# A change to a kernel

A Trainium2 kernel in Tile. Each change is traced through the code before it is run; then its result is given, and at the end why.

## The inputs

From the reference program:

~~~python
D_MODEL = 2048
BATCH = 1
SEQ = 256
DEPTH = 1
N_MIXERS = 3
N_HEADS = 16
HEAD_DIM = D_MODEL // N_HEADS
D_FF = 4 * D_MODEL
CONV_WIDTH = 31
MOBA_BLOCK = 256
MOBA_TOPK = 3
MOBA_Q_CHUNK = 16
FOX_Q_BLOCK = 128
NORM_EPS = 1e-6
NEG_INF = -1e30
LAYER_MIXERS = tuple(i % N_MIXERS for i in range(DEPTH))
N_CONV = LAYER_MIXERS.count(0)
N_MOBA = LAYER_MIXERS.count(1)
N_FOX = LAYER_MIXERS.count(2)
kernel_name = 'hybrid_conv_moba_fox_decoder'
_drawn_inputs = setup_inputs
def setup_inputs(seed: int = 0) -> dict:
    key = jax.random.key(seed)
    ks = iter(jax.random.split(key, 32))
    d = D_MODEL
    sd = d ** -0.5
    return {
        'x': _normal(next(ks), (BATCH, SEQ, d), 1.0),
        'c': _normal(next(ks), (BATCH, d), 1.0),
        'norm1_g': 1.0 + _normal(next(ks), (DEPTH, d), 0.02),
        'norm2_g': 1.0 + _normal(next(ks), (DEPTH, d), 0.02),
        'mod_w': _normal(next(ks), (DEPTH, d, 6 * d), 0.5 * sd),
        'mod_b': _normal(next(ks), (DEPTH, 6 * d), 0.02),
        'mlp_w1': _normal(next(ks), (DEPTH, d, D_FF), sd),
        'mlp_w2': _normal(next(ks), (DEPTH, D_FF, d), D_FF ** -0.5),
        'conv_w_in': _normal(next(ks), (N_CONV, d, 2 * d), sd),
        'conv_b_in': _normal(next(ks), (N_CONV, 2 * d), 0.02),
        'conv_dw_w': _normal(next(ks), (N_CONV, CONV_WIDTH, d), CONV_WIDTH ** -0.5),
        'conv_dw_b': _normal(next(ks), (N_CONV, d), 0.02),
        'conv_ln_g': 1.0 + _normal(next(ks), (N_CONV, d), 0.02),
        'conv_ln_b': _normal(next(ks), (N_CONV, d), 0.02),
        'conv_w_out': _normal(next(ks), (N_CONV, d, d), sd),
        'conv_b_out': _normal(next(ks), (N_CONV, d), 0.02),
        'moba_w_qkv': _normal(next(ks), (N_MOBA, d, 3 * d), sd),
        'moba_q_g': 1.0 + _normal(next(ks), (N_MOBA, HEAD_DIM), 0.02),
        'moba_k_g': 1.0 + _normal(next(ks), (N_MOBA, HEAD_DIM), 0.02),
        'moba_w_o': _normal(next(ks), (N_MOBA, d, d), sd),
        'fox_w_in': _normal(next(ks), (N_FOX, d, 4 * d + N_HEADS), sd),
        'fox_b_f': 2.0 + _normal(next(ks), (N_FOX, N_HEADS), 0.5),
        'fox_q_g': 1.0 + _normal(next(ks), (N_FOX, HEAD_DIM), 0.02),
        'fox_k_g': 1.0 + _normal(next(ks), (N_FOX, HEAD_DIM), 0.02),
        'fox_w_o': _normal(next(ks), (N_FOX, d, d), sd),
    }
def setup_inputs(seed=0):
    import zlib
    import numpy as np
    out = dict(_drawn_inputs(seed))
    spreads = {}
    factors = {'norm1_g': 4.607,
     'norm2_g': 3.335,
     'conv_b_in': 4.783,
     'conv_ln_g': 4.246,
     'conv_ln_b': 4.767,
     'conv_b_out': 2.942,
     'conv_dw_b': 7.004}
    for name, (base, spread) in spreads.items():
        noise = np.random.default_rng([zlib.crc32(name.encode()), seed]).standard_normal(out[name].shape)
        drawn = base * np.exp(spread * noise) if base else spread * noise
        out[name] = jnp.asarray(drawn.astype(out[name].dtype))
    for name, factor in factors.items():
        out[name] = (out[name] * factor).astype(out[name].dtype)
    return out
~~~

## The kernel

This version passes the check below. Parts that the changes do not touch are left out, as marked.

~~~python
from contextlib import ExitStack
from itertools import chain
import concourse.bass as bass
import concourse.tile as tile
from concourse import mybir
from concourse._compat import with_exitstack
F32 = mybir.dt.float32
F32R = mybir.dt.float32r
AF = mybir.ActivationFunctionType
ALU = mybir.AluOpType
PSUM = bass.MemoryType.PSUM
P = 128
T = 256
D = 2048
KT = D // P
FF = 4 * D
QUARTERS = FF // D
# ... lines 18 to 29 left out
SH1, SC1, G1, SH2, SC2, G2 = range(6)
# ... lines 31 to 33 left out
COLS += [w * KT + k for w in (SH2, G2) for k in range(KT)]
# ... lines 35 to 37 left out
CONV_AT = {9: (0,), 10: (1,), 11: (2,), 12: (9,), 13: (10,), 14: (12,), 15: (14,)}
ADVANCE = {7: 24, 8: 34, 9: 34, 10: 34, 11: 34, 12: 32, 13: 37, 14: 99}
SHIFT = 2
COPY_AT = {8: 0, 9: 1, 10: 2, 11: 9, 12: 10, 13: 12}
PADDING = 960
UNSHIFTED = 7
LATE_IN = [0] * 8 + [4, 4, 4, 4, 4, 3, 2, 7]
LATE_OUT = [1, 1, 2, 2, 2, 2, 1, 1]
COLS_IN = 4
URGENT = 400
HELD = 8
EARLY_U = 5
UNSCALED = 2
# ... lines 51 to 60 stand in the diff
SLOTS = [(0, name) for name in "PRCAQB"] + [(1, "P"), (0, "U")] + [(1, name) for name in "RCAQBU"]
SUMS = {"R": "C", "Q": "A", "U": "B"}
PLACES = [[(10, (0, 0)), (19, (0, 1)), (28, (0, 2))]]
PLACES += [[(7, (c - 1, 3)), (14, (c, 0)), (21, (c, 1)), (28, (c, 2))] for c in range(1, CHUNKS - 1)]
PLACES[-1] += [(28, (CHUNKS - 2, 3))]
PLACES += [[(0, (CHUNKS - 1, n)) for n in range(4)]]
@with_exitstack
def conv_block(ctx: ExitStack, tc: tile.TileContext, x, vec, dwq, c_row, mod_r, mod_c, w_first, w_in, w_out, w1, w2, out):
    nc = tc.nc
    const = ctx.enter_context(tc.tile_pool(name="const", bufs=1))
    wts = ctx.enter_context(tc.tile_pool(name="wts", bufs=1))
    acts = ctx.enter_context(tc.tile_pool(name="acts", bufs=1))
    scratch = ctx.enter_context(tc.tile_pool(name="scratch", bufs=1, space=bass.MemoryType.DRAM))
    tmp = ctx.enter_context(tc.tile_pool(name="tmp", bufs=2))
    ps = ctx.enter_context(tc.tile_pool(name="ps", bufs=2, space=PSUM))
# ... lines 76 to 84 left out
    def col(name, j=0, n=1):
# ... lines 86 to 98 left out
    def clear_ends(ub):
        nc.gpsimd.memset(ub[:, 0:PAD], 0.0)
        nc.gpsimd.memset(ub[:, PAD + T :], 0.0)
    for ub in ubufs:
        clear_ends(ub)
    for i in range(2):
        p = ps.tile([P, 2, 2 * T], F32, name="mm", bufs=2)
        for n in range(2):
            at = 8 * i + 4 * n
            nc.tensor.matmul(p[:, n, :], ones[0:1, :], cond[0:1, at : at + 4, :], start=True, stop=True)
        nc.scalar.activation(cond[:, 8 * i : 8 * i + 8, :].rearrange("p k n -> p (k n)"), p.rearrange("p a b -> p (a b)"), AF.Silu)
    cb = cond.rearrange("p k n -> p (k n)")
# ... lines 111 to 116 stand in the diff
    warm = const.tile([P, 2], F32, name="warm")
    other = warm[:, 1:2]
    def table(func, after):
        nc.scalar.activation(warm[:, 0:1], after, func)
    table(AF.Abs_reciprocal_sqrt, cond[:, KT - 1, 0:1])
    def urgent():
        return tc.high_priority(offset=URGENT)
    HALF = KT // 2
    raw = {}
    parts = {}
    shown = {}
    order = []
# ... lines 129 to 131 left out
    def source(key):
# ... lines 133 to 135 left out
        if kind == "col":
# ... lines 137 to 143 left out
        if kind == "up":
            return w1[key[1], key[2], key[3]]
        if kind == "down":
# ... lines 147 to 152 left out
    def top_up():
        while todo and waiting[home(todo[0])] < room[home(todo[0])]:
            key = todo.pop(0)
# ... lines 156 to 161 left out
            elif tag == "x":
                raw[key] = x_pool.tile([P, KT, T], F32, name="x1")
            else:
                raw[key] = v2
                with tc.issue_after(state["load"].ins):
                    state["load"] = nc.sync.dma_start(dwq_sb, dwq)
            with tc.issue_after(state["load"].ins) if "load" in state else ExitStack():
                if key in SPLIT_LOADS or key[0] == "down" or key[0] == "up" and key[1:3] not in [(0, n) for n in range(4)]:
                    first_half = nc.sync.dma_start(raw[key][:, 0:HALF], source(key)[:, 0:HALF])
                    with tc.issue_after(first_half.ins):
                        state["load"] = nc.sync.dma_start(raw[key][:, HALF:], source(key)[:, HALF:])
                else:
                    state["load"] = nc.sync.dma_start(raw[key], source(key))
    def take(key):
        assert order[state["used"]] == key, (order[state["used"]], key)
# ... lines 177 to 179 left out
        return raw.pop(key)
    def split_w(key, engine):
        w = take(key)
        if key[:2] == ("up", 0) and key[2] < UNSCALED:
            shown[key] = w
        halves = []
        for h in range(2):
# ... lines 187 to 189 left out
            with tc.issue_after(state["silu"]) if key == ("out", 1, 1) else ExitStack():
                state["w_hi"] = nc.scalar.activation(hi, w[:, ks, :], AF.Copy).ins
            by = nc.vector if key == ("in", HELD, 0) and h == 0 else engine
            with tc.issue_after(state["e_end"]) if key[0] == "out" and engine is nc.vector else ExitStack():
                end = by.tensor_tensor(lo, w[:, ks, :], hi.bitcast(F32), op=ALU.subtract)
            if by is nc.gpsimd:
                state["pool"] = end.ins
            halves.append((hi, lo))
        parts[key] = halves
    def split_act(dst, src, on_act=True):
        if on_act:
            state["hi_end"] = nc.scalar.activation(dst[:, :, 0:T], src, AF.Copy).ins
        else:
            nc.vector.tensor_copy(dst[:, :, 0:T], src)
        state["lo_end"] = nc.vector.tensor_tensor(dst[:, :, T : 2 * T], src, dst[:, :, 0:T].bitcast(F32), op=ALU.subtract).ins
# ... lines 205 to 234 left out
    def turn(k2):
        b = two()
        nc.vector.transpose(b.rearrange("p a t -> p (a t)"), pair_of(xs, k2).rearrange("p a t -> p (a t)"))
        nc.sync.dma_start(turned[2 * k2 : 2 * k2 + 2].rearrange("k p t -> p k t"), b)
    last_on = {}
    def ordered(engine, op):
        with tc.issue_after(last_on[engine]) if engine in last_on else ExitStack():
            last_on[engine] = op().ins
    def on_dve_next(call, *args, **kw):
        ordered("dve", lambda: call(*args, **kw))
    def on_act_next(*args, **kw):
        ordered("act", lambda: nc.scalar.activation(*args, **kw))
    def flip(dst, src):
        on_dve_next(nc.vector.transpose, dst, src)
    def store_blocks(t, b):
        flat = scratch.tile([4, 32, 4, P], F32, name="flat", bufs=4)
        ordered("act", lambda: nc.scalar.dma_start(flat.rearrange("a i g m -> (a i) (g m)"), b))
        return flat
    def load_blocks(w, flat):
        ordered("act", lambda: nc.scalar.dma_start(w.rearrange("p (a m) -> p a m", a=4), flat.rearrange("a i g m -> (i g) a m")))
# ... lines 255 to 260 left out
    def u_high(dst, t, w):
        hi, _, src = views(dst, t, w)
        on_act_next(hi, src, AF.Copy)
    def u_low(dst, t, w):
        hi, lo, src = views(dst, t, w)
        on_dve_next(nc.vector.tensor_tensor, lo, src, hi.bitcast(F32), op=ALU.subtract)
    def new_u(chunk):
        if chunk == CHUNKS - 1:
            return mp.tile([P, 4, 2 * T], F32R, name="s", bufs=5)
        return mp.tile([P, 4, 2 * T], F32R, name="u2", bufs=2)
# ... lines 271 to 275 left out
    def combine(a, b, rest):
        a, b, *rest = [w.rearrange("p (k n) -> p k n", k=4) for w in (a, b, *rest)]
        for part in range(2):
# ... lines 279 to 285 left out
            nc.vector.tensor_tensor(b, a, block(0, 0), op=ALU.add)
# ... lines 287 to 289 left out
            keep("Q", a)
# ... lines 291 to 296 left out
    def quad_key(chunk, s, name):
        q, h = divmod(chunk, 2)
        return ("up", q, 4 * h + "ABPC".index(name), s)
    def left_of(name, k):
        if name in combos:
            return [combos[name][:, k, n : n + P] for n in (0, P)]
        t, kh = {"A": (0, 0), "B": (0, 1), "C": (1, 1), "P": (1, 0)}[name]
        at = HALF * kh + k
        return [hl[at // 2][:, at % 2, n : n + P] for n in (t * P, T + t * P)]
    def whole_of(name, k):
        return whole_u[:, k, :]
    def down_order(chunk):
        return (0, 1) if chunk == 0 else (1, 0)
    events = []
    for at, places in enumerate(PLACES):
        slots = [("slot", at + 1, name, s, a) for s, name in SLOTS for a in range(2)]
        done = 0
        for upto, (chunk, n) in places:
# ... lines 315 to 326 stand in the diff
            return []
        ev = events[j]
        if ev[0] == "down":
            _, chunk, n, c, a = ev
            return [("down", chunk // 2, 2 * n + chunk % 2, c)] if a == 0 else []
        keys = []
        if ev[4] == 0 and ev[2] in "ABC":
            keys.append(quad_key(ev[1], ev[3], ev[2]))
        return keys
    def needs_sum(j):
        if j < len(events) and events[j][0] == "slot" and events[j][2] in "RU" and events[j][4] == 0:
            return [quad_key(events[j][1], events[j][3], SUMS[events[j][2]])]
# ... lines 339 to 344 left out
    def script():
# ... lines 346 to 352 left out
        for j, ev in enumerate(events):
            if j + AHEAD < len(events):
                yield fresh(needs(j + AHEAD) + needs_sum(j + AHEAD + 1))
            yield at_event.get(ev, [])
    e_tiles = []
    def load_e(chunk, s):
        key = quad_key(chunk, s, "P")
        for a in range(2):
            ks = slice(a * HALF, (a + 1) * HALF)
            nc.gpsimd.dma_start(e_tiles[s][:, ks], source(key)[:, ks])
        for a in range(2):
            ks = slice(a * HALF, (a + 1) * HALF)
            nc.gpsimd.dma_start(e_tiles[s][:, ks], source(quad_key(chunk, s, "A"))[:, ks], accum_op=ALU.add)
    def weights_of(ev):
        ks = slice(ev[4] * HALF, (ev[4] + 1) * HALF)
        if ev[0] == "down":
            _, chunk, n, c, a = ev
            return raw_of(("down", chunk // 2, 2 * n + chunk % 2, c))[:, ks]
        _, chunk, name, s, a = ev
        if name in "PRU":
            return e_tiles[s][:, ks]
        return raw_of(quad_key(chunk, s, {"Q": "A"}.get(name, name)))[:, ks]
    def add_weights(ev):
        _, chunk, name, s, a = ev
        ks = slice(a * HALF, (a + 1) * HALF)
        total, other_one = e_tiles[s][:, ks], raw_of(quad_key(chunk, s, SUMS[name]))[:, ks]
        if name == "Q":
            on_dve_next(nc.vector.tensor_tensor, other_one, total, other_one, op=ALU.subtract)
        else:
            on_dve_next(nc.vector.tensor_tensor, total, total, other_one, op=ALU.add)
    def prepare(j):
        if j >= len(events):
            return
        ev = events[j]
        with urgent():
            w = weights_of(ev)
            whole = ev[0] == "slot" and ev[2] in NATIVE
            if not whole:
                hi = wts.tile([P, HALF, P], F32R, name="hi", bufs=6)
                lo = wts.tile([P, HALF, P], F32R, name="lo", bufs=6)
                on_act_next(hi, w, AF.Copy)
            if j + 1 < len(events) and events[j + 1][0] == "slot" and events[j + 1][2] in SUMS:
                add_weights(events[j + 1])
            if whole:
                parts[ev] = [w[:, 4 * kk : 4 * kk + 4, :].rearrange("p k n -> p (k n)") for kk in range(2)]
# ... lines 398 to 414 stand in the diff
        spare = ps.tile([P, 2, 2 * T], F32, name="mm", bufs=2)
        accs = [ps_two().rearrange("p a t -> p (a t)") for _ in range(2)]
        banks = {"A": whole[:, 0, :], "R": whole[:, 1, :], "P": accs[0], "U": accs[0], "Q": accs[1]}
        banks["B"], banks["C"] = [ps.tile([P, 512], F32, name=name, bufs=1) for name in ("small", "row")]
        sp, sa, s2, s4, b1, b2, b3 = room_two
        tasks = {}
        flats = []
        def at_tick(j, *fns):
            tasks.setdefault(j, []).extend(fns)
        jobs_down = [(chunk, n) for chunk in range(CHUNKS) for n in range(4)]
        def sums_of(job):
            chunk, n = job
            if job == jobs_down[-1]:
                return [(0, slice(0, 512), whole[:, 0, :])] + [(1, slice(h * T, h * T + T), accs[h][:, 0:T]) for h in range(2)]
            at = jobs_down.index(job) - (4 * CHUNKS - 6)
            p = whole if at > 0 and at % 2 else spare
            return [(t, slice(0, 512), p[:, t, :]) for t in range(2)]
        def y_at(n, t, cs):
            return y[:, t, 512 * n + cs.start : 512 * n + cs.stop]
        def preload(job):
            for t, cs, p in sums_of(job):
                on_act_next(p, y_at(job[1], t, cs), AF.Copy)
        def dve(*args, **kw):
            return lambda: on_dve_next(tt, *args, **kw)
        def turn(j, ticks, dst, t, b, w):
            stored, loaded, relu, high, low = ticks
            at_tick(j + stored, lambda: flats.append(store_blocks(t, b)))
            at_tick(j + loaded, lambda: load_blocks(w, flats.pop(0)))
            at_tick(j + relu, lambda: square_relu(w))
            at_tick(j + high, lambda: u_high(dst(), t, w))
            at_tick(j + low, lambda: u_low(dst(), t, w))
        def u_of(chunk, g):
            def tile_of():
                if u2[chunk][g] is None:
                    u2[chunk][g] = new_u(chunk)
                return u2[chunk][g]
            return tile_of
        def after_slot(j, chunk, name):
            def late(usual, at_end):
                return [usual if chunk < CHUNKS - 1 else at_end]
            if name == "U" and chunk < CHUNKS - 1:
                at_tick(j + 1, lambda: load_e(chunk + 1, 1))
            if name == "P":
                at_tick(j + 1, lambda: on_act_next(sp, banks["P"], AF.Copy))
            if name == "A":
# ... lines 460 to 477 stand in the diff
                for kk, w in enumerate(parts.pop(ev)):
                    if name in NATIVE:
                        state["three_end"] = nc.tensor.matmul(
                            banks[name], whole_of(name, 4 * s + 2 * a + kk), w, start=s == a == kk == 0, stop=s == a == kk == 1
                        )
                        continue
                    three(banks[name], left_of(name, 4 * s + 2 * a + kk), w, s == a == kk == 0, s == a == kk == 1)
            state["mm_end"] = state["three_end"]
            if s == a == 1:
                after_slot(j, chunk, name)
            if (name, s, a) == ("U", 0, 1) and chunk < CHUNKS - 1:
                at_tick(j + 1, lambda: load_e(chunk + 1, 0))
        def down(j, ev):
            _, chunk, n, c, a = ev
            job = (chunk, n)
            steps = [(4 * c + 2 * a + kk, w, r) for kk, w in enumerate(parts[ev]) for r in sums_of(job)]
            if job == jobs_down[-1]:
                if (c, a) != (down_order(chunk)[-1], 1):
                    return
                steps = [(4 * c + 2 * a + kk, w, r) for r in sums_of(job)
                         for c in down_order(chunk) for a in range(2) for kk, w in enumerate(parts["down", chunk, n, c, a])]
            with tc.issue_after(state["mm_end"].ins):
                for k, w, (t, cs, p) in steps:
                    m = u2[chunk][k // 4][:, k % 4, :]
                    three(p, [m[:, x : x + P] for x in (t * P, T + t * P)], [x[:, cs] for x in w],
                          chunk == 0 and k == 0, (k // 4, k % 4) == (down_order(chunk)[-1], 3), False)
            state["mm_end"] = state["three_end"]
            if (c, a) == (down_order(chunk)[-1], 1):
                after_down(j, job)
        def after_down(j, job):
            chunk, n = job
            at = jobs_down.index(job)
            if chunk < CHUNKS - 1:
                for t, cs, p in sums_of(job):
                    at_tick(j + 1, lambda t=t, cs=cs, p=p: on_act_next(y_at(n, t, cs), p, AF.Copy))
                ready = [at + 1] if at < 4 * CHUNKS - 6 else [at + 2]
            else:
                j += n == 0
                for t, cs, p in sums_of(job):
                    at_tick(j + 1, lambda t=t, cs=cs, p=p: finish_y(n, t, cs, p))
                ready = [at + 2]
            for nxt in ready:
                if nxt < len(jobs_down) and jobs_down[nxt][0]:
                    at_tick(j + 2, lambda nxt=nxt: preload(jobs_down[nxt]))
        def finish_y(n, t, cs, p):
# ... lines 523 to 531 stand in the diff
        for j, ev in enumerate(events):
            prepare(j + AHEAD)
            with urgent():
                for fn in tasks.pop(j, ()):
                    fn()
                for key in at_event.get(ev, []):
                    ordered("dve", lambda: mod_col(key[1]))
            if ev[0] == "slot":
# ... lines 540 to 556 stand in the diff
                    fn()
    row_ps = []
    pending = []
    def mod_chunk(nb, kg):
        w = take(("mod", nb, kg))
        group = next(g for g in GROUPS if nb in g)
        b = group.index(nb)
        begin, end = b == 0 and kg == 0, b == len(group) - 1 and kg == 3
        if begin:
            mod_finish()
            row_ps.append(ps.tile([P, 512], F32, name="row", bufs=1))
        for k in range(4):
            state["row_end"] = nc.tensor.matmul(
# ... lines 570 to 572 left out
        if end:
            r = tmp.tile([P, 512], F32, name="rowsb", bufs=1)
            with urgent(), tc.issue_after(state["hi_end"]):
                nc.scalar.activation(r, row_ps.pop(), AF.Copy)
            pending.append(([4 * nb for nb in group], 4, r))
    def shift_row(at, w):
        if at == 0:
            row_ps.append(ps.tile([P, 512], F32, name="row", bufs=1))
# ... lines 581 to 586 left out
    def fold_shift():
# ... lines 588 to 590 left out
        with urgent():
            nc.scalar.activation(r[:, 0 : n * P], row_ps.pop()[:, 0 : n * P], AF.Copy)
            for j in range(n):
                nc.tensor.matmul(p[:, j : j + 1], r[:, j * P : (j + 1) * P], col("pick", 0, 1), start=True, stop=True)
            nc.scalar.activation(shc, p[:, 0:n], AF.Copy)
    def mod_bias(at, n, src):
        cs = slice(at, at + n)
        which, k = divmod(at, KT)
        if which in amps:
            g = col("n1g" if which == SC1 else "n2g", k, n)
            nc.vector.tensor_tensor(src, src, col("modb", at, n), op=ALU.add)
            nc.vector.tensor_tensor(amps[which][:, k : k + n], src, g, op=ALU.mult)
        else:
            return nc.vector.tensor_tensor(modc[:, cs], src, col("modb", at, n), op=ALU.add)
    def mod_finish():
        while pending:
            ats, nj, r = pending.pop(0)
            n = len(ats)
            p = ps.tile([P, 512], F32, name="row", bufs=1)
            with urgent():
                for j in range(nj):
                    state["fold_end"] = nc.tensor.matmul(
                        p[:, n * j : n * j + n], r[:, j * P : (j + 1) * P], col("pick", 0, n), start=True, stop=True
                    )
                for b, at in enumerate(ats):
                    with tc.issue_after(state["lo_end"]) if "lo_end" in state else ExitStack():
                        mod_bias(at, nj, p[:, 0 : nj * n].rearrange("p (j n) -> p n j", n=n)[:, b, :])
    def mod_col_halves(at):
        w = take(("col", at))
        which, k = divmod(at, KT)
        accs = [modc[:, at : at + 1], other]
# ... lines 622 to 626 left out
        in_order(lambda: nc.vector.scalar_tensor_tensor(
            accs[0], accs[0], other, col("modb", at), op0=ALU.add, op1=ALU.add
        ))
        if which in amps:
            in_order(lambda: nc.vector.tensor_tensor(amps[which][:, k : k + 1], accs[0], col("n1g", k), op=ALU.mult))
    def mod_col(at):
        w = take(("col", at)).rearrange("p k n -> p (k n)")
        which, k = divmod(at, KT)
        acc = modc[:, at : at + 1]
        if which == SH2 and "cond" in state:
            n = HALF * P
            for half, total in zip(state["cond"], (acc, rest2[:, k : k + 1])):
# ... lines 639 to 641 left out
        with tc.issue_after(state["e_end"]) if "e_end" in state else ExitStack():
            nc.vector.scalar_tensor_tensor(w, w, 1.0, cb, op0=ALU.mult, op1=ALU.mult, accum_out=acc)
        if which in amps:
            return nc.vector.scalar_tensor_tensor(
                amps[which][:, k : k + 1], acc, col("modb", at), col("n1g", k), op0=ALU.add, op1=ALU.mult
# ... lines 647 to 655 left out
    def mcol(which, k):
        return modc[:, which * KT + k : which * KT + k + 1]
    def column_sum(p, tiles, first=True, last=True):
        for i, s in enumerate(tiles):
            nc.tensor.matmul(
                p, ones, s, start=first and i == 0, stop=last and i == len(tiles) - 1
            )
    def inverse_root(ms, src, scale, r, then=None):
# ... lines 664 to 670 left out
        nc.vector.scalar_tensor_tensor(ms, src, EPS / scale, q, op0=ALU.add, op1=ALU.mult)
        nc.vector.scalar_tensor_tensor(r, ms, 3.0 / scale, guess, op0=ALU.subtract, op1=ALU.mult)
        return r
    def rms_factor(total, ms, r, times=1):
        return inverse_root(ms, total, 1.0 / (times * D), r)
# ... lines 676 to 683 left out
    def spread(r):
        return r[:, None, :].to_broadcast([P, 2, T])
# ... lines 686 to 689 left out
    def scaled(k2, r):
        n = two()
        nc.vector.tensor_tensor(n, pair_of(xs, k2), spread(r), op=ALU.mult)
        return n
    def modulate(k2, n, sh, sc, h):
        for c in range(2):
            k = 2 * k2 + c
            nc.scalar.activation(h[:, c, :], n[:, c, :], AF.Identity, scale=amps[sc][:, k : k + 1], bias=mcol(sh, k))
        split_act(new_hl(k2), h)
    def squares(src, s=None):
        s = cp.tile([P, 4, T], F32, name="sq", bufs=1) if s is None else s
        nc.scalar.activation(s, src, AF.Square)
# ... lines 702 to 708 stand in the diff
        return job[0] == "up" and job[2] > 1
    quota = {("in", i): n for i, n in enumerate(LATE_IN)}
    quota.update({("out", i): LATE_OUT[i] for i in range(HALF)})
    after = {}
    for job in jobs:
        n = quota.get(job, 0)
# ... lines 715 to 724 stand in the diff
        return [("first", k) for k in ks]
    for k in range(KT):
        order += by_col(k) + held_w(k)
    order += [jobs[HELD] + (0,), ("vec", 0), jobs[HELD] + (1,)]
    parts_early = [("out", 1, 0)]
    for n, job in enumerate(jobs):
        if n >= HELD and n < len(jobs) - 1:
            order += [jobs[n + 1] + (c,) for c in range(2) if jobs[n + 1] + (c,) not in order]
        if n == len(jobs) - 1:
            plan = script()
            order += chain(*[next(plan) for _ in range(AHEAD)])
        if n == KT - 1:
            order += parts_early
        if job == ("out", 0):
            order += [("x", 0)]
        order += after[job]
    order += chain(*plan)
    def splits(job):
        for c in range(2):
            if job + (c,) in parts_early:
                continue
            on_pool = job[0] == "in" or job in POOLED
            with urgent():
                split_w(job + (c,), nc.gpsimd if on_pool else nc.vector)
    def evac(p, cs=slice(0, 2), out=None):
        t1 = two()[:, cs, :]
        t2 = two()[:, cs, :] if out is None else out
        nc.scalar.activation(t1, p[:, cs, T : 2 * T], AF.Copy)
        nc.vector.tensor_tensor(t2, p[:, cs, 0:T], t1, op=ALU.add)
# ... lines 754 to 777 left out
    for _ in range(2):
        p = ps.tile([P, 2, 2 * T], F32, name="mm", bufs=2)
        held += [pair(p[:, n, :]) for n in range(2)]
    held += [ps.tile([P, 2, T], F32, name="acc", bufs=2) for _ in range(2)]
    held += [pair(ps.tile([P, 512], F32, name=name, bufs=1)) for name in ("small", "row")]
    def in_order(op):
        with tc.issue_after(state["dve"].ins) if "dve" in state else ExitStack():
            state["dve"] = op()
    def first_mm(k, h):
        w = take(("first", k))
        with tc.issue_after(state["step_end"].ins) if k else ExitStack():
# ... lines 789 to 795 left out
    def take_col(at):
        if ("col", at) in SPLIT_LOADS:
# ... lines 798 to 804 left out
    for k in range(KT):
# ... lines 806 to 820 left out
        state["hi_end"] = nc.scalar.activation(hl[k // 2][:, c, 0:T], h, AF.Copy).ins
# ... lines 822 to 839 left out
    def tap_of(ct, j):
        return u[ct][:, j : j + T], col("dww", ct * TAPS + j)
    def tap(out, acc, ct, j):
        s, w = tap_of(ct, j)
        if j == 0:
            nc.vector.tensor_scalar(out, s, w, col("dwb", ct), op0=ALU.mult, op1=ALU.add)
        elif acc is None and ct < UNSHIFTED:
            nc.vector.tensor_scalar(out, s, w, None, op0=ALU.mult)
        elif acc is None:
            nc.vector.scalar_tensor_tensor(out, s, w, state["small"][:, T : 2 * T], op0=ALU.mult, op1=ALU.add)
        else:
            nc.vector.scalar_tensor_tensor(out, s, w, acc, op0=ALU.mult, op1=ALU.add)
    def join(out, acc, s):
        nc.vector.tensor_tensor(out, acc, s, op=ALU.add)
# ... lines 854 to 862 left out
    def stream():
        tail = iter(())
        for ct in on_dve:
            steps = conv_steps(ct)
            for _ in range((TAPS - 1) // 2):
# ... lines 868 to 871 left out
            for _ in tail:
                yield
            tail = steps
        for _ in tail:
            yield
    conv_taps = stream()
    def advance(n):
        for _ in range(n):
# ... lines 880 to 887 left out
    def add_shift(tiles, n):
        by = state["small"][:, None, T : 2 * T].to_broadcast([P, n, T])
        nc.vector.tensor_tensor(tiles, tiles, by, op=ALU.add)
    def sum_round(pairs, first=False, last=()):
        for n, tiles in enumerate(zip(*pairs)):
            for m, t in enumerate(tiles):
                g = 2 * n + m
                state["stats_end"] = nc.tensor.matmul(
                    state["small"][32 * g : 32 * g + 32, 0:T], ones[:, 0:32], t, start=first, stop=m in last,
# ... lines 897 to 901 left out
    def fold_stats(sums):
        st = ps.tile([P, 2, 2 * T], F32, name="mm", bufs=2)
        for n in range(2):
            nc.tensor.matmul(st[:, n, 0:T], col("fold", n * P, P), sums, start=True, stop=False)
        return st
    def add_stats(st, pairs, last):
        for n, (d, q) in enumerate(pairs):
            stop = last and n == len(pairs) - 1
# ... lines 910 to 912 left out
    def copy_wide(ct, both=True):
        wides[ct] = cp.tile([P, 4, T + 28], F32, name="wide", bufs=2)
        for q in range(4):
            for g in range(4):
                dst = wides[ct][32 * q : 32 * q + 32, g, :]
                src = u[ct][32 * g : 32 * g + 32, q : q + T + 28]
                if both and (g % 2 or (q, g) == (3, 2)):
                    state["copied"] = nc.vector.tensor_copy(dst, src).ins
# ... lines 921 to 923 left out
    def make_diag(ct):
        diags[ct] = cp.tile([P, 32, 32], F32, name="diag", bufs=2)
        at = PE_TILES.index(ct)
        with tc.issue_after(state["pool"]):
            nc.gpsimd.tensor_tensor(
                diags[ct],
                col("same", 0, 32)[:, None, :].to_broadcast([P, 32, 32]),
                dwq_sb[:, 32 * at : 32 * at + 32][:, :, None].to_broadcast([P, 32, 32]),
                op=ALU.mult,
            )
    def pe_conv(ct, sq=None):
        wide = wides.pop(ct)
        diag = diags.pop(ct)
        p = ps.tile([P, 2, 2 * T], F32, name="mm", bufs=2)[:, 0, 0:T] if sq is None else ps_two()[:, 0, :]
        if sq is not None:
            nc.tensor.matmul(p, col("ident", 0, P), state["shift"], start=True, stop=False)
# ... lines 940 to 945 left out
        with urgent():
            if ct == 14:
                nc.vector.scalar_tensor_tensor(cv(ct), p, col("dwb", ct), state["shift"], op0=ALU.add, op1=ALU.add)
            elif sq is None:
                nc.scalar.activation(cv(ct), p, AF.Identity, bias=col("dwb", ct))
            else:
                nc.vector.tensor_scalar(cv(ct), p, col("dwb", ct), None, op0=ALU.add)
                nc.scalar.activation(sq, p, AF.Square, bias=col("dwb", ct))
    def gate(i, t2):
        sg = two()[:, 0, :]
        state["sg"] = nc.scalar.activation(sg, t2[:, 1, :], AF.Sigmoid, bias=col("b_in", KT + i))
        u[i] = ubufs[i % len(ubufs)]
        nc.vector.scalar_tensor_tensor(
            u[i][:, PAD : PAD + T], t2[:, 0, :], col("b_in", i), sg, op0=ALU.add, op1=ALU.mult
# ... lines 960 to 965 left out
    with urgent():
        split_w(jobs[HELD] + (0,), nc.gpsimd)
        take(("vec", 0))
        with tc.issue_after(state["w_hi"]):
            gate(0, held[0])
        for i in range(1, 6):
            gate(i, held[i])
        with tc.issue_after(state["sg"].ins):
            split_w(jobs[HELD] + (1,), nc.gpsimd)
        with tc.issue_after(state["w_hi"]):
            gate(6, held[6])
        gate(7, held[7])
    advance(ADVANCE[HELD - 1])
    for n, job in enumerate(jobs):
        if n < HELD:
            continue
        for ct in CONV_AT.get(n, ()) + ((15,) if n == KT - 1 else ()):
            make_diag(ct)
# ... lines 984 to 991 stand in the diff
            with tc.issue_after(state["sg"].ins) if n == HELD else ExitStack():
                copy_wide(COPY_AT[n], False)
        if n == KT - 1:
            for key in parts_early:
                split_w(key, nc.gpsimd)
        kind, i = job[0], job[-1]
        if kind == "out" and i > 0:
            p = ps_two()
        elif not by_tokens(job):
            p = ps.tile([P, 2, 2 * T], F32, name="mm", bufs=2)
        if by_tokens(job) and i == 2:
            sums = ps.tile([P, 2, 2 * T], F32, name="mm", bufs=2)
        plain = kind == "up" and job[1] == 0 and i < UNSCALED
        if job == ("up", 0, 0):
            mm(p, 0, job + (0,), xa, range(SIDE))
            for at in range(2 * UNSCALED):
                shift_row(at, shown.pop(("up", 0, at // 2, at % 2)))
# ... lines 1009 to 1011 left out
        elif job in K_OUTER:
# ... lines 1013 to 1015 left out
        elif kind == "in":
            rows = list(after[job]) if i < KT - 1 else []
# ... lines 1018 to 1020 left out
            for c in range(2) if i < KT - 1 else (1, 0):
                for ks in (range(HALF), range(HALF, KT)):
                    mm(p, c, job + (c,), hl, ks, i == KT - 1)
                    with tc.issue_after(state["mm_end"].ins):
# ... lines 1025 to 1033 left out
        if kind == "in":
# ... lines 1035 to 1045 left out
            for ct in CONV_AT.get(n, ()):
                with tc.issue_after(state["mm_end"].ins):
                    mix(ct)
            advance(ADVANCE.get(n, 0))
            if n == KT - 2:
                with tc.issue_after(state["mm_end"].ins):
# ... lines 1052 to 1056 left out
            with tc.issue_after(state["conv_end"].ins):
                stats(2)
            with tc.issue_after(state["stats_end"].ins):
# ... lines 1060 to 1064 left out
            sums = two()[:, 0, :]
            rows = after[job][COLS_IN:]
            with urgent(), tc.issue_after(state["conv_end"].ins):
                sum_round([(cv(k), sq[:, k - 12, :]) for k in (12, 13)], last=(1,))
                sum_round([(cv(14), sq[:, 2, :])], last=(0,))
                nc.scalar.activation(sums, state["small"][:, 0:T], AF.Copy)
            with tc.issue_after(state["stats_end"].ins):
                mods(rows[:1])
            with urgent(), tc.issue_after(state["row_end"].ins):
                st = fold_stats(sums)
                add_stats(st, [(cv(15), sq15[:, 1, :])], True)
            conv_pool.__exit__(None, None, None)
            early_scope.__exit__(None, None, None)
# ... lines 1078 to 1083 stand in the diff
            top_up()
            with tc.issue_after(state["sum_end"].ins):
                mods(rows[1:-1])
            nc.vector.tensor_tensor(gb, modc[:, G1 * KT : G1 * KT + KT], col("b_out", 0, KT), op=ALU.mult)
            with urgent():
                mu = cvp.tile([P, T], F32, name="mu")
                mu2 = cvp.tile([P, T], F32, name="mu2")
                factor = ps.tile([P, 512], F32, name="small", bufs=1)
                ms = factor[:, T : 2 * T]
                nc.scalar.activation(mu, st[:, 0, 0:T], AF.Copy, scale=1.0 / D)
                nc.scalar.activation(mu2, st[:, 0, 0:T], AF.Square, scale=1.0 / D)
                nc.vector.scalar_tensor_tensor(ms, st[:, 1, 0:T], 1.0 / D, mu2, op0=ALU.mult, op1=ALU.subtract)
                r = inverse_root(ms, ms, 1.0, factor[:, 0:T], AF.Silu)
            for k2 in range(HALF):
                e = two()
                f = ps_two()
                with urgent():
                    nc.gpsimd.tensor_tensor(e, pair_of(cvs, k2), spread(mu), op=ALU.subtract)
                    state["e_end"] = nc.vector.tensor_tensor(e, e, spread(r), op=ALU.mult).ins
                    for c in range(2):
                        k = 2 * k2 + c
                        with tc.issue_after(state["hi_end"]) if k2 else ExitStack():
                            state["silu"] = nc.scalar.activation(
                                f[:, c, :], e[:, c, :], AF.Silu, bias=col("lnb", k), scale=col("lng", k)
                            ).ins
                    split_act(new_hl(k2), f, k2 % 2 == 0)
            state["e_end"] = state["lo_end"]
            with tc.issue_after(state["row_end"].ins):
# ... lines 1112 to 1116 left out
            mp = ctx.enter_context(tc.tile_pool(name="mlp", bufs=1, side="right"))
            shz = mp.tile([P, KT, 32], F32, name="u2", bufs=2)
            nc.gpsimd.memset(shz, 0.0)
            u2 = [[None] * 2 for _ in range(CHUNKS)]
            combos = {}
            turned = scratch.tile([KT, P, T], F32, name="turned")
            xa = [None] * HALF
            continue
        if kind == "out":
# ... lines 1126 to 1129 left out
            with urgent():
# ... lines 1131 to 1133 left out
                nc.vector.tensor_tensor(xp, t2, xp, op=ALU.add)
            ss = two()
            nc.scalar.activation(ss, xp, AF.Square)
            if i == 0:
                nc.gpsimd.tensor_tensor(sqacc, ss[:, 0, :], ss[:, 1, :], op=ALU.add)
            elif i < HALF - 1:
                for c in range(2):
                    nc.gpsimd.tensor_tensor(sqacc, sqacc, ss[:, c, :], op=ALU.add)
# ... lines 1142 to 1147 left out
            if i % 2 == 0:
                four = mp.tile([P, 4, 2 * T], F32R, name="s", bufs=5)
            xa[i] = four[:, 2 * (i % 2) : 2 * (i % 2) + 2, :]
            split_act(xa[i], a)
            turn(i)
            if i == IN_PSUM[0]:
                state["cond"] = []
                for h in range(2):
                    half = ps.tile([P, 2, 2 * T], F32, name="mm", bufs=2).rearrange("p a b -> p (a b)")
                    nc.scalar.activation(half, cb[:, h * HALF * P : (h + 1) * HALF * P], AF.Copy)
                    state["cond"].append(half)
            if i == IN_PSUM[-1] + 1:
                del state["cond"]
            mods(after[job])
            if i == HALF - 2:
                table(AF.Abs_reciprocal_sqrt, ss[:, 0, 0:1])
            if i == HALF - 1:
                mod_finish()
                cs = slice(SH2 * KT, SH2 * KT + KT)
                nc.vector.tensor_tensor(rest2, rest2, col("modb", SH2 * KT, KT), op=ALU.add)
                nc.vector.tensor_tensor(modc[:, cs], modc[:, cs], rest2, op=ALU.add)
                nc.scalar.activation(shz[:, :, 0], modc[:, SH2 * KT : SH2 * KT + KT], AF.Copy)
# ... lines 1170 to 1173 left out
        elif kind == "up":
# ... lines 1175 to 1184 left out
                        nc.scalar.activation(t2[:, c, :], t2[:, c, :], AF.Relu, bias=shc[:, at : at + 1])
                    nc.vector.tensor_tensor(a, t2, t2, op=ALU.mult)
                if i == 0:
                    u2[0][0] = new_u(0)
                split_act(u2[0][0][:, 2 * i : 2 * i + 2, :], a)
            elif i == 3:
                u2[0][1] = new_u(0)
                combine_last((room_two[6], room_two[3]))
                with urgent():
                    for t in range(2):
                        flip(room_two[4 + t], sums[:, t, :])
            mods(after[job])
# ... lines 1197 to 1204 stand in the diff
    mlp()
def kernel(x, c, norm1_g, norm2_g, mod_w, mod_b, mlp_w1, mlp_w2, conv_w_in, conv_b_in, conv_dw_w,
           conv_dw_b, conv_ln_g, conv_ln_b, conv_w_out, conv_b_out, **unused):
    import numpy as np
    import concourse.bacc as bacc
    from concourse.bass_utils import run_bass_kernel_spmd
    def cols(a):
        return np.asarray(a).reshape(-1, P).T
    def blocks(w):
        kk, n = w.shape
        return np.ascontiguousarray(w.reshape(kk // D, KT, P, n // P, P).transpose(3, 0, 2, 1, 4))
    dww = np.asarray(conv_dw_w)[0].reshape(TAPS, KT, P).transpose(2, 1, 0).reshape(P, KT * TAPS)
    taps = np.zeros((32, D), np.float32)
# ... lines 1218 to 1225 left out
    mod_c = m.T.reshape(6 * KT, P, D)[COLS]
# ... lines 1227 to 1255 left out
    out = nc.dram_tensor("out", (P, 2, D), F32, kind="ExternalOutput").ap()
# ... lines 1257 to 1260 left out
    return np.ascontiguousarray(y.transpose(1, 0, 2).reshape(T, D))[None]
~~~

## The check

Each version is built for the chip and then run in the instruction-level simulator with its race detector on. The run must end, and the outputs must be finite and agree with the reference within bounds. A version can fail by a data race, a semaphore race, a deadlock, NaN or inf, wrong values, a read of memory that it has not written, or a refusal by the build. The simulator fills memory that was never written with NaN and refuses most reads of bytes that still belong to an earlier tile. Tile gives a tile its slot at its first write; tiles of one tag take their slots in the order in which the code first writes them, while other ready work may be reordered; a deadlock over slots is found when the kernel is built.

## Change 1, to the kernel above

~~~diff
--- before.py
+++ after.py
@@ -51,10 +51,9 @@
 K_OUTER = [("out", 0), ("up", 0, 1)]
 SIDE = 14
 SPLIT_LOADS = [("col", SC1 * KT + KT - 1), ("col", SH1 * KT + KT - 1), ("first", KT - 1)]
-POOLED = [("out", i) for i in range(6)] + [("up", 0, 1), ("up", 0, 2)]
+POOLED = [("out", i) for i in range(6)]
 IN_PSUM = range(1, 6)
-LATE_GATE = {("up", 0): [1, 1, 2, 2]}
-GATES_EARLY = 6
+GATES = [3, 3, 3, 3, 2, 2]
 CHUNKS = 8
 AHEAD = 5
 NATIVE = "U"
@@ -111,6 +110,7 @@
     nc.scalar.activation(c_silu, col("c", 0, KT), AF.Silu)
     state = {"used": 0}
     modc = const.tile([P, 6 * KT], F32, name="modc")
+    nc.gpsimd.memset(modc, 0.0)
     for w in (SC1, G1, SC2, G2):
         nc.vector.tensor_scalar(col("modb", w * KT, KT), col("modb", w * KT, KT), 1.0, None, op0=ALU.add)
     amps = {w: const.tile([P, KT], F32, name=f"amp{w}") for w in (SC1, SC2)}
@@ -315,12 +315,10 @@
             events += slots[done:upto] + [("down", chunk, n, c, a) for c in down_order(chunk) for a in range(2)]
             done = upto
     at_event = {}
-    gates_left = [("col", G2 * KT + k) for k in range(GATES_EARLY, KT)]
-    for chunk in range(CHUNKS - 2):
-        at_event["down", chunk, 1, down_order(chunk)[0], 0] = [gates_left.pop(0)]
-    for n in (2, 3):
-        for a in range(2):
-            at_event["down", CHUNKS - 2, n, 1, a] = [gates_left.pop(0)]
+    gates_left = [("col", G2 * KT + k) for k in range(KT)]
+    for places, count in zip(PLACES, GATES):
+        for _, (chunk, n) in places[:count]:
+            at_event["down", chunk, n, down_order(chunk)[0], 0] = [gates_left.pop(0)]
     assert not gates_left
     def needs(j):
         if j >= len(events):
@@ -398,17 +396,17 @@
                 return
             on_dve_next(nc.vector.tensor_tensor, lo, w, hi.bitcast(F32), op=ALU.subtract)
             parts[ev] = [[x[:, 4 * kk : 4 * kk + 4, :].rearrange("p k n -> p (k n)") for x in (hi, lo)] for kk in range(2)]
-    def fetch(n):
-        pieces = []
-        for t in range(2):
-            b = room_two[2 * (n % 3) + t]
-            for g in range(4):
-                nc.sync.dma_start(
-                    b[32 * g : 32 * g + 32, :].rearrange("p (a t) -> p a t", t=32),
-                    turned[4 * n : 4 * n + 4, :, 32 * (4 * t + g) : 32 * (4 * t + g) + 32].rearrange("k (a p) t -> p (k a) t", p=32),
-                )
-            pieces.append(b)
-        return pieces
+    residual = {}
+    def fetch():
+        tile_of = mp.tile([P, 4, 512], F32, name="s", bufs=5)
+        for n in range(len(residual) // 2, len(residual) // 2 + 2):
+            for t in range(2):
+                b = residual[n, t] = tile_of[:, 2 * (n % 2) + t, :]
+                for g in range(4):
+                    state["load"] = nc.sync.dma_start(
+                        b[32 * g : 32 * g + 32, :].rearrange("p (a t) -> p a t", t=32),
+                        turned[4 * n : 4 * n + 4, :, 32 * (4 * t + g) : 32 * (4 * t + g) + 32].rearrange("k (a p) t -> p (k a) t", p=32),
+                    )
     def mlp():
         tt = nc.vector.tensor_tensor
         whole = ps.tile([P, 2, 2 * T], F32, name="mm", bufs=2)
@@ -460,18 +458,18 @@
                 at_tick(j + 1, lambda: on_act_next(sa, banks["A"], AF.Copy))
                 at_tick(j + 2, dve(s2, sa, banks["R"], op=ALU.subtract), dve(s4, sp, s2, op=ALU.add))
                 at_tick(j + 3, dve(s4, banks["C"], s4, op=ALU.subtract), lambda: flip(b1, s4))
-                turn(j, (7, 10, *late(18, 12), *late(20, 12), *late(21, 13)), u_of(chunk, 1), 0, b1, b1)
+                turn(j, (*late(7, 4), *late(10, 8), *late(18, 13), *late(20, 13), *late(21, 14)), u_of(chunk, 1), 0, b1, b1)
             if name == "Q":
                 at_tick(j + 1, dve(s2, banks["Q"], s2, op=ALU.add))
                 at_tick(j + 2, lambda: on_dve_next(nc.vector.scalar_tensor_tensor, sp, s2, -1.0, sp, op0=ALU.mult, op1=ALU.subtract),
                         lambda: flip(b2, sp))
-                turn(j, (6, 9, *late(16, 11), *late(19, 11), *late(20, 12)), u_of(chunk, 1), 1, b2, b2)
+                turn(j, (*late(6, 3), *late(9, 7), *late(16, 12), *late(19, 12), *late(20, 13)), u_of(chunk, 1), 1, b2, b2)
             if name == "B":
                 at_tick(j + 1, dve(sa, banks["B"], sa, op=ALU.add), lambda: flip(b3, sa))
-                turn(j, (5, 8, *late(15, 10), *late(18, 10), *late(19, 11)), u_of(chunk, 0), 0, b3, b3)
+                turn(j, (*late(5, 3), *late(8, 6), *late(15, 11), *late(18, 11), *late(19, 12)), u_of(chunk, 0), 0, b3, b3)
             if name == "U":
                 at_tick(j + 1, dve(s2, banks["U"], s2, op=ALU.add), lambda: flip(s4, s2))
-                turn(j, (4, 7, *late(14, 9), *late(17, 9), *late(18, 10)), u_of(chunk, 0), 1, s4, s4)
+                turn(j, (*late(4, 2), *late(7, 5), *late(14, 9), *late(17, 9), *late(18, 10)), u_of(chunk, 0), 1, s4, s4)
         def slot(j, ev):
             _, chunk, name, s, a = ev
             with tc.issue_after(state["mm_end"].ins):
@@ -523,9 +521,8 @@
             s = y_at(n, t, cs)
             at_d = slice(512 * n + cs.start, 512 * n + cs.stop)
             on_dve_next(tt, s, p, cb[:, at_d], op=ALU.mult)
-            on_dve_next(tt, s, s, residual[n][t][:, cs], op=ALU.add)
+            on_dve_next(tt, s, s, residual[n, t][:, cs], op=ALU.add)
             nc.sync.dma_start(out[:, t, at_d], s)
-        residual = {}
         at_tick(events.index(("down", CHUNKS - 2, 2, 1, 0)) + 1, lambda: preload((CHUNKS - 2, 3)))
         for t, w in enumerate((s4, sp)):
             turn(0, (0, 4, 8, 8, 9), u_of(0, 1), t, (b1, b2)[t], w)
@@ -540,17 +537,17 @@
                 slot(j, ev)
             else:
                 down(j, ev)
-            if ev == ("down", CHUNKS - 2, 3, 0, 0):
+            if ev == ("down", CHUNKS - 3, 3, 0, 0):
+                ordered("dve", lambda: nc.vector.transpose(flipped, modc[:, 4 * KT : 6 * KT]))
                 gates = scratch.tile([1, D], F32, name="gates")
+                for g in range(4):
+                    nc.gpsimd.dma_start(
+                        gates[0].rearrange("(k g j) -> g k j", k=KT, g=4)[g], flipped[32 * g + KT : 32 * g + 2 * KT, :]
+                    )
+                nc.gpsimd.dma_start(cb, gates.to_broadcast([P, D]))
+            if ev in (("slot", CHUNKS - 1, "Q", 1, 1), ("down", CHUNKS - 2, 2, 1, 1)):
                 with tc.issue_after(state["load"].ins):
-                    stored = nc.sync.dma_start(gates[0].rearrange("(k p) -> p k", p=P), modc[:, G2 * KT : G2 * KT + KT])
-                with tc.issue_after(stored.ins):
-                    state["load"] = nc.sync.dma_start(cb, gates.to_broadcast([P, D]))
-            if ev[0] == "down" and ev[3:] == (down_order(ev[1])[0], 0):
-                job = ev[1:3]
-                if job[0] == CHUNKS - 1:
-                    with tc.issue_after(state["load"].ins):
-                        residual[job[1]] = fetch(job[1])
+                    fetch()
         with urgent():
             for j in sorted(tasks):
                 for fn in tasks[j]:
@@ -702,7 +699,6 @@
         return s
     late = [("mod", nb, kg) for nb in ROWS for kg in range(4)] + [("col", SH2 * KT + k) for k in range(COLS_IN, KT)]
     cols_in = [("col", SH2 * KT + k) for k in range(COLS_IN)]
-    last = [("col", G2 * KT + k) for k in range(GATES_EARLY)]
     jobs = [("in", i) for i in range(KT)] + [("out", i) for i in range(HALF)]
     jobs += [("up", 0, i) for i in range(4)]
     def by_tokens(job):
@@ -715,10 +711,7 @@
         after[job], late = late[:n], late[n:]
         if job == ("in", KT - 1):
             after[job] = cols_in + after[job]
-        if job[:2] in LATE_GATE:
-            n = LATE_GATE[job[:2]][job[2]]
-            after[job], last = last[:n], last[n:]
-    assert not late and not last
+    assert not late
     def by_col(k):
         return [("col", SC1 * KT + k), ("col", SH1 * KT + k)]
     def held_w(*ks):
@@ -984,8 +977,6 @@
         if n < len(jobs) - 1:
             splits(jobs[n + 1])
         else:
-            for s in range(2):
-                load_e(1, s)
             for j in range(AHEAD):
                 prepare(j)
         if n in COPY_AT:
@@ -1078,6 +1069,7 @@
             x_pool = ctx.enter_context(tc.tile_pool(name="res", bufs=1))
             room["x"] = 1
             shc = x_pool.tile([P, 2 * UNSCALED], F32, name="shc")
+            flipped = x_pool.tile([P, 32], F32, name="flipped")
             gb = x_pool.tile([P, KT], F32, name="gb")
             rest2 = x_pool.tile([P, KT], F32, name="rest2")
             nc.gpsimd.memset(rest2, 0.0)
@@ -1197,8 +1189,10 @@
             if i == 1:
                 room_two = [flat_two() for _ in range(6)] + [tmp.tile([P, 512], F32, name="rowsb", bufs=1)]
                 combos = {name: mp.tile([P, HALF, 2 * P], F32R, name="s", bufs=5) for name in "RQ"}
+                e_tiles += [mp.tile([P, KT, P], F32, name="s", bufs=5) for _ in range(2)]
                 whole_u = mp.tile([P, HALF, P], F32, name="s", bufs=5)
-                e_tiles += [mp.tile([P, KT, P], F32, name="s", bufs=5) for _ in range(2)]
+                for s in range(2):
+                    load_e(1, s)
                 y = xs.rearrange("p k t -> p (k t)").rearrange("p (b f) -> p b f", b=2)
             if i == 2:
                 combine(*room_two[1:3], (room_two[6], room_two[3]))
~~~

### Trace

1. Hunks in order.
- POOLED drops ("up",0,1) and ("up",0,2); GATES replaces LATE_GATE and GATES_EARLY.
- A Pool memset covers `modc`.
- `at_event` is rebuilt for 16 gate columns.
- `fetch` now allocates tag "s" tiles of [P,4,512] and fills dict `residual`.
- Last-chunk ticks of `turn` change for stored, loaded, relu, high and low.
- `residual[n, t]` replaces `residual[n][t]`.
- Gates go through a DVE transpose into `flipped` and five Pool DMAs into `gates` and `cb`.
- `last` disappears from the job lists.
- The `load_e(1, s)` calls move to up job 1, with `e_tiles` ahead of `whole_u`.
- `flipped` [P,32] is added to `x_pool`.

2. Splits. `on_pool = job[0] == "in" or job in POOLED` now sends up 1 and 2 to nc.vector. The `e_end` edge applies only to key[0]=="out". `state["pool"]` is read only by `make_diag`, in the "in" phase. Both operands are SBUF, and out jobs 6 and 7 already take the vector path. This is legal.

3. Gate counts. GATES sums to 3+3+3+3+2+2=16, and G2 has 16 columns. PLACES[0] gives (0,0),(0,1),(0,2); PLACES[1] gives (0,3),(1,0),(1,1); PLACES[4] gives (3,3),(4,0); PLACES[5] gives (4,3),(5,0). The list is emptied exactly. Each key uses `down_order(chunk)[0]`: chunk 0 has c=0 and the rest c=1, and these events exist. `script` yields `at_event.get(ev, [])` at the same place where `mlp` takes them, after the fresh keys of j+AHEAD, so the `order` assertion agrees. Its opening lines are left out, but they concern the lead-in.

4. `after[job]` for up jobs becomes `late[:0]`, empty. `assert not late` is unaffected, since LATE_GATE drew from `last`. `mods([])` has its body left out; nothing printed makes an empty list a problem.

5. Is all of `modc[:, 4*KT:6*KT]` written before the transpose? Columns 64..79 are SC2. `mod_bias` sends SC2 to `amps`, leaving `modc` untouched, so these would be NaN; `nc.gpsimd.memset(modc, 0.0)` fills them. The memset is traced before every accumulation into `modc`, and Tile orders the overlapping writes. Columns 80..95 are G2, the last taken at (5,0), while the transpose is traced at ("down",5,3,0,0), inside PLACES[6]. That event exists because `down_order(5)` is (1,0).

6. Is the layout right? DVE transposes 32x32 blocks, as the Trainium skill says in its VectorE page. So flipped[32g+c, j] = modc[32g+j, 64+c]. Rows 32g+16..32g+31 hold c=16+k, which is G2 column k at partition 32g+j. The destination "(k g j) -> g k j" at [g] is a [16,32] view addressing 128k+32g+j. Channel index 128k+p with p=32g+j matches. Four writes cover all 2048 elements.

7. Is `cb` still needed when it is overwritten? `mod_col` reads `cb`; its last call is at (5,0). `finish_y` reads it in chunk 7. The broadcast DMA reads `gates` from four earlier DMAs on the same queue. Queue order would not be enough, but `gates` is a pool tile, so Tile puts completion waits on them.

8. Tag "s", five slots. Out jobs 0,2,4,6 hold four. From up job 1 on, first writes now go e0, e1, then combos R and Q, then `whole_u`: five tiles. e0 takes the fifth slot and e1 needs one `xa` tile released. Could that release depend on the Pool queue behind e1's DMA? The weights of up 1 are split on DVE now, so the matmuls that finish with `xa` need nothing printed on Pool later. The exact readers of `xa` in up 1..3 are left out; the old order also needed four of the five slots from `xa` before mlp. No cycle appears.

9. Late in chunk 7, slot indices are: (0,U) 14,15; (1,R) 16,17; (1,C) 18,19; (1,A) 20,21; (1,Q) 22,23; (1,B) 24,25; (1,U) 26,27. e0 is last read at 15, R at 17, Q at 23, e1 and `whole_u` at 27. New first writes: fetch one after 23, fetch two at down (6,2,1,1), u_of(7,1), u_of(7,0). The first three can take the slots of e0, R and Q. The fourth is traced after slot 27 and takes e1 or `whole_u`. Every releasing matmul stands earlier in code and its loads on SP stand ahead of the fetch. Four live tiles fit five slots.

10. Fetch contents. The first call has len 0, so n=0,1; the range is fixed before the dict grows. The second has len 4, so n=2,3. Index 2*(n%2)+t covers 0..3. Each b is [P,512], 16 blocks of 32, and the source has (k a)=16. Both calls precede `finish_y`, whose first tick is in chunk 7. `turned` is a pool tile, so its reads wait for the stores.

11. Ticks, with A(1,1)=0, Q=2, B=4, U=6. Flips: A 3, Q 4, B 5, U 7. Stores: 4, 5, 7, 8. Loads: 8, 9, 10, 11. `flats.pop(0)` meets A,Q,B,U in that order, and at most four are out; at tick 8 the A load and U store involve the first and fourth. Relu: A 13, Q 14, B 15, U 15, after the loads. Highs: A 13, Q 14, B 15, U 15. Lows: A 14, Q 15, B 16, U 16. Down (6,2) occupies 7..10, (6,3) 11..14, and (7,0) starts at 15 with c=1, which reads group 1; its last low is a tick-15 task, run before `down`. Group 0 is read from 17, after 16.

12. Does the earlier load harm `b1`, `b2`, `b3` or `s4`? Each is stored before it is loaded, and residuals no longer occupy `room_two`. The rewrite of `s4` by the U flip at 7 follows A's flip at 3. Closed.

13. Space: `flipped` adds 128 bytes per partition. The total cannot be formed from the printed lines. DVE transpose is fp32 SBUF to SBUF as in `flip`, and no PSUM use changes.

14. Weighing: no certain fault follows. The riskiest new access is the transpose over the SC2 columns, closed by `nc.gpsimd.memset(modc, 0.0)`; next is the "s" slot sequence, closed by the releases in steps 8 and 9. The remaining doubt is slot order around `xa`, whose reads are left out, and the small growth. The forecast is a pass.

Verdict before the run: it passes the check (chance of passing: 82 in 100).

### Result

The version passed the check. It also gave the right result on a Trainium2 chip.

## Why change 1 passed

A near version read memory that it had not written, or went out of bounds:

~~~text
RuntimeError: Attempt to read data for sbuf tensor modc_116 (id: 19) accessed memory that's partially uninitialized
~~~

From that version to this one:

~~~diff
--- before.py
+++ after.py
@@ -111,4 +111,5 @@
     state = {"used": 0}
     modc = const.tile([P, 6 * KT], F32, name="modc")
+    nc.gpsimd.memset(modc, 0.0)
     for w in (SC1, G1, SC2, G2):
         nc.vector.tensor_scalar(col("modb", w * KT, KT), col("modb", w * KT, KT), 1.0, None, op0=ALU.add)
~~~

The easiest break is the new read `nc.vector.transpose(flipped, modc[:, 4 * KT : 6 * KT])`. It covers columns 64 to 95, but only the G2 columns 80 to 95 are wanted. The printed `mod_bias` puts a G1 or SC2 result into `modc` only when `which` is not in `amps`. For SC2 it writes `amps[which]` and leaves columns 64 to 79 of `modc` unwritten.

The added `nc.gpsimd.memset(modc, 0.0)` gives those columns defined bytes. The zeros land in rows of `flipped` that the four DMAs into `gates` skip, since they read only `flipped[32 * g + KT : 32 * g + 2 * KT, :]`.

The near version differs only by the absence of this memset. Its message names tensor `modc_116` and a read of memory that is "partially uninitialized", which fits half-written columns. The message does not name the instruction; the transpose is the likely reader.

The deciding rule comes from the check's description and the message: every byte a VectorE operand reads must have been written, even if its result is discarded. All 16 G2 columns are in place, because the last is computed at down (5,0) and the transpose is traced at ("down",5,3,0,0). The version passed and also gave the right result on a chip.

The trace in hindsight. The forecast was right. Step 5 decided it: it named the SC2 columns 64..79 as unwritten and the memset as the line that fills them, which the near version's message bears out. A recount of GATES (16), the slot indices, and the last chunk's stores, loads, highs and lows agrees with steps 3, 9 and 11. Step 5 took the `mod_bias` route for SC2 although the contents of `ROWS` are left out. Step 4 rested on the hidden body of `mods`, step 8 on the hidden reads of `xa`, step 13 on a space total that cannot be formed. The pass settles these for the build and the simulator: no slot deadlock, enough room, an empty `mods` list harmless.

To carry over. When a change reads a whole block of a shared tile to reach part of it, as a 32x32 transpose does, list who writes every column of the block, including the ones whose result is thrown away.
